# Slot-tag assignment for the value tiles of retention heads 1 to 3, amid interleaved output projections

A Trainium2 kernel in Tile, reviewed for correctness before it was run.

## The reference

~~~python
import math
import jax, jax.numpy as jnp
from jax import lax
import numpy as np
D_MODEL = 1024
BATCH = 1
SEQ = 512
DEPTH = 2
N_MIXERS = 2
EPS = 1e-6
BLOCK = 128
RET_HEADS = D_MODEL // 256
RET_DK = 256
RET_DV = 2 * RET_DK
RET_QK = RET_HEADS * RET_DK
RET_V = RET_HEADS * RET_DV
RET_IN = 2 * RET_QK + 2 * RET_V
ROPE_BASE = 10000.0
SB_HEADS = D_MODEL // 64
SB_DH = 64
SB_IN = 3 * SB_HEADS * SB_DH
D_FF = 2816
CONV_W = 3
kernel_name = "hybrid_retention_stickbreaking_convffn"
def _rmsnorm(x, g):
    xf = x.astype(jnp.float32)
    y = xf * lax.rsqrt(jnp.mean(xf * xf, axis=-1, keepdims=True) + EPS)
    return (y * g.astype(jnp.float32)).astype(x.dtype)
def _rotary(x, cos, sin):
    x1, x2 = jnp.split(x, 2, axis=-1)
    c = cos[None, :, None, :]
    s = sin[None, :, None, :]
    return jnp.concatenate([x1 * c - x2 * s, x1 * s + x2 * c], axis=-1)
def _retention(h, w_in, w_out):
    B_, S_, _ = h.shape
    nc = S_ // BLOCK
    proj = h @ w_in
    q, k, v, g = jnp.split(proj, [RET_QK, 2 * RET_QK, 2 * RET_QK + RET_V], axis=-1)
    pos = jnp.arange(S_, dtype=jnp.float32)
    inv_freq = ROPE_BASE ** (-jnp.arange(0, RET_DK, 2, dtype=jnp.float32) / RET_DK)
    ang = pos[:, None] * inv_freq[None, :]
    cos, sin = jnp.cos(ang), jnp.sin(ang)
    q = _rotary(q.reshape(B_, S_, RET_HEADS, RET_DK).astype(jnp.float32), cos, sin)
    k = _rotary(k.reshape(B_, S_, RET_HEADS, RET_DK).astype(jnp.float32), cos, sin) * (RET_DK ** -0.5)
    v = v.reshape(B_, S_, RET_HEADS, RET_DV).astype(jnp.float32)
    qc = q.transpose(0, 2, 1, 3).reshape(B_, RET_HEADS, nc, BLOCK, RET_DK)
    kc = k.transpose(0, 2, 1, 3).reshape(B_, RET_HEADS, nc, BLOCK, RET_DK)
    vc = v.transpose(0, 2, 1, 3).reshape(B_, RET_HEADS, nc, BLOCK, RET_DV)
    log_g = jnp.log(1.0 - 2.0 ** (-5.0 - jnp.arange(RET_HEADS, dtype=jnp.float32)))
    cpos = jnp.arange(BLOCK, dtype=jnp.float32)
    diff = cpos[:, None] - cpos[None, :]
    dmat = jnp.where(diff[None] >= 0,
                     jnp.exp(jnp.maximum(diff, 0.0)[None] * log_g[:, None, None]), 0.0)
    scores = jnp.einsum('bhncd,bhnkd->bhnck', qc, kc) * dmat[None, :, None]
    intra = jnp.einsum('bhnck,bhnke->bhnce', scores, vc)
    q_dec = qc * jnp.exp((cpos + 1.0)[None, :] * log_g[:, None])[None, :, None, :, None]
    k_dec = kc * jnp.exp((BLOCK - 1.0 - cpos)[None, :] * log_g[:, None])[None, :, None, :, None]
    chunk_decay = jnp.exp(BLOCK * log_g)[None, :, None, None]
    def step(state, xs):
        qd, kd, vv = xs
        out = jnp.einsum('bhcd,bhde->bhce', qd, state)
        state = chunk_decay * state + jnp.einsum('bhkd,bhke->bhde', kd, vv)
        return state, out
    state0 = jnp.zeros((B_, RET_HEADS, RET_DK, RET_DV), jnp.float32)
    _, cross = lax.scan(step, state0, (jnp.moveaxis(q_dec, 2, 0), jnp.moveaxis(k_dec, 2, 0),
                                       jnp.moveaxis(vc, 2, 0)))
    o = intra + jnp.moveaxis(cross, 0, 2)
    o = o.reshape(B_, RET_HEADS, S_, RET_DV)
    o = o * lax.rsqrt(jnp.mean(o * o, axis=-1, keepdims=True) + EPS)
    o = o.transpose(0, 2, 1, 3).reshape(B_, S_, RET_V)
    y = jax.nn.silu(g.astype(jnp.float32)) * o
    return y.astype(h.dtype) @ w_out
def _stick_breaking(h, w_in, w_out):
    B_, S_, _ = h.shape
    nb = S_ // BLOCK
    scale = 1.0 / math.sqrt(SB_DH)
    proj = h @ w_in
    q, k, v = jnp.split(proj, 3, axis=-1)
    to_heads = lambda a: a.reshape(B_, S_, SB_HEADS, SB_DH).transpose(0, 2, 1, 3).astype(jnp.float32)
    q, k, v = to_heads(q), to_heads(k), to_heads(v)
    outs = []
    for i in range(nb):
        qb = q[:, :, i * BLOCK:(i + 1) * BLOCK]
        t_pos = i * BLOCK + jnp.arange(BLOCK)
        kp = jnp.moveaxis(k[:, :, :(i + 1) * BLOCK].reshape(B_, SB_HEADS, i + 1, BLOCK, SB_DH), 2, 0)
        vp = jnp.moveaxis(v[:, :, :(i + 1) * BLOCK].reshape(B_, SB_HEADS, i + 1, BLOCK, SB_DH), 2, 0)
        def step(carry, xs, qb=qb, t_pos=t_pos):
            suffix, acc = carry
            kb, vb, j = xs
            z = jnp.einsum('bhqd,bhkd->bhqk', qb, kb) * scale
            s_pos = j * BLOCK + jnp.arange(BLOCK)
            mask = s_pos[None, :] < t_pos[:, None]
            log1m = jnp.where(mask, jax.nn.log_sigmoid(-z), 0.0)
            excl = lax.cumsum(log1m, axis=3, reverse=True) - log1m
            log_a = jax.nn.log_sigmoid(z) + excl + suffix[..., None]
            a = jnp.where(mask, jnp.exp(log_a), 0.0)
            acc = acc + jnp.einsum('bhqk,bhkd->bhqd', a, vb)
            suffix = suffix + jnp.sum(log1m, axis=3)
            return (suffix, acc), None
        init = (jnp.zeros((B_, SB_HEADS, BLOCK), jnp.float32),
                jnp.zeros((B_, SB_HEADS, BLOCK, SB_DH), jnp.float32))
        (_, acc), _ = lax.scan(step, init, (kp, vp, jnp.arange(i + 1)), reverse=True)
        outs.append(acc)
    o = jnp.concatenate(outs, axis=2)
    o = o.transpose(0, 2, 1, 3).reshape(B_, S_, SB_HEADS * SB_DH)
    return o.astype(h.dtype) @ w_out
def _conv_ffn(h, w_up, conv_w, conv_b, w_down):
    u = h @ w_up
    u = lax.conv_general_dilated(u, conv_w[:, None, :].astype(u.dtype), window_strides=(1,),
                                 padding=[(CONV_W - 1, 0)],
                                 dimension_numbers=('NWC', 'WIO', 'NWC'),
                                 feature_group_count=2 * D_FF) + conv_b
    gate, val = jnp.split(u, 2, axis=-1)
    return (jax.nn.silu(gate) * val) @ w_down
def setup_inputs(seed: int = 0) -> dict:
    key = jax.random.key(seed)
    ks = jax.random.split(key, 16)
    n_ret = (DEPTH + 1) // 2
    n_sb = DEPTH // 2
    nrm = lambda k, shape, fan_in: jax.random.normal(k, shape, jnp.float32) * fan_in ** -0.5
    gain = lambda k, shape: 1.0 + 0.02 * jax.random.normal(k, shape, jnp.float32)
    return {
        "x": jax.random.normal(ks[0], (BATCH, SEQ, D_MODEL), jnp.float32),
        "ret_norm": gain(ks[1], (n_ret, D_MODEL)),
        "ret_w_in": nrm(ks[2], (n_ret, D_MODEL, RET_IN), D_MODEL),
        "ret_w_out": nrm(ks[3], (n_ret, RET_V, D_MODEL), RET_V),
        "sb_norm": gain(ks[4], (n_sb, D_MODEL)),
        "sb_w_in": nrm(ks[5], (n_sb, D_MODEL, SB_IN), D_MODEL),
        "sb_w_out": nrm(ks[6], (n_sb, SB_HEADS * SB_DH, D_MODEL), SB_HEADS * SB_DH),
        "ffn_norm": gain(ks[7], (DEPTH, D_MODEL)),
        "ffn_w_up": nrm(ks[8], (DEPTH, D_MODEL, 2 * D_FF), D_MODEL),
        "ffn_conv_w": nrm(ks[9], (DEPTH, CONV_W, 2 * D_FF), CONV_W),
        "ffn_conv_b": 0.02 * jax.random.normal(ks[10], (DEPTH, 2 * D_FF), jnp.float32),
        "ffn_w_down": nrm(ks[11], (DEPTH, D_FF, D_MODEL), D_FF),
        "final_norm": gain(ks[12], (D_MODEL,)),
    }
def reference(x, ret_norm, ret_w_in, ret_w_out, sb_norm, sb_w_in, sb_w_out,
              ffn_norm, ffn_w_up, ffn_conv_w, ffn_conv_b, ffn_w_down, final_norm):
    for i in range(DEPTH):
        j = i // N_MIXERS
        if i % N_MIXERS == 0:
            x = x + _retention(_rmsnorm(x, ret_norm[j]), ret_w_in[j], ret_w_out[j])
        else:
            x = x + _stick_breaking(_rmsnorm(x, sb_norm[j]), sb_w_in[j], sb_w_out[j])
        x = x + _conv_ffn(_rmsnorm(x, ffn_norm[i]), ffn_w_up[i], ffn_conv_w[i],
                          ffn_conv_b[i], ffn_w_down[i])
    return _rmsnorm(x, final_norm)
_drawn_inputs = setup_inputs
def setup_inputs(seed=0):
    import zlib
    import numpy as np
    out = dict(_drawn_inputs(seed))
    spreads = {}
    factors = {'sb_norm': 5.093, 'ffn_norm': 3.006, 'ffn_conv_b': 3.062, 'final_norm': 2.89}
    for name, (base, spread) in spreads.items():
        noise = np.random.default_rng([zlib.crc32(name.encode()), seed]).standard_normal(out[name].shape)
        drawn = base * np.exp(spread * noise) if base else spread * noise
        out[name] = __import__('jax').numpy.asarray(drawn.astype(out[name].dtype))
    for name, factor in factors.items():
        out[name] = (out[name] * factor).astype(out[name].dtype)
    return out
~~~

## The kernel before

This version deadlocked:

~~~text
DeadlockException: Deadlock detected!
Tile dc_546_2703 (needed by I-2704, InstDMACopy from kernel.py::359) is waiting for a slot of tag 'dc' of pool 'ret_2' (bufs=1); all of that tag's slots are held by dc_403_1901.
Tile vv_540_2691 (needed by I-2693, InstTensorCopy from kernel.py::99) is waiting for a slot of tag 'vv' of pool 'ret_2' (bufs=6); all of that tag's slots are held by vv_387_1821, vv_388_1822, vv_389_1825, vv_390_1826, vv_391_1829, vv_392_1830.
Tile att_427_1994 (needed by I-1995, InstMatmult from kernel.py::114) is waiting for a slot of tag 'att' of pool 'pa_1' (bufs=4); all of that tag's slots are held by att_416_1942, att_419_1948, att_421_1962, att_424_1978.
Tile pp_417_1945 (needed by I-1946, InstTensorTensor from kernel.py::369) is waiting for a slot of tag 'pp' of pool 'ret_2' (bufs=7); all of that tag's slots are held by pp_334_1544, pp_406_1912, pp_407_1913, pp_410_1925, pp_411_1926, pp_414_1938, pp_415_1939.
Tile hi_461_2196 (needed by I-2199, InstTensorCopy from kernel.py::109) is waiting for a slot of tag 'hi' of pool 'wp' (bufs=4); all of that tag's slots are held by hi_444_2034, hi_447_2066, hi_450_2098, hi_458_2164.
Tile raw_488_2325 (needed by I-2328, InstDMACopy from kernel.py::108) is waiting for a slot of tag 'raw' of pool 'wp' (bufs=3); all of that tag's slots are held by raw_460_2195, raw_463_2227, raw_474_2283.
If the tiles on a line above must be live at the same time, raise bufs= for their tag or give some of them another tag.
[cut]
~~~

~~~python
from contextlib import ExitStack
import numpy as np
import concourse.bass as bass
import concourse.tile as tile
from concourse import mybir
from concourse._compat import with_exitstack
F32 = mybir.dt.float32
F32R = mybir.dt.float32r
AF = mybir.ActivationFunctionType
ALU = mybir.AluOpType
AX = mybir.AxisListType
P = 128
D = 1024
S = 512
KD = D // P
NT = S // P
EPS = 1e-6
RH, DK, DV = 4, 256, 512
SBH, DH = 16, 64
NPAIR = SBH // 2
DFF = 2816
NF = DFF // P
CH = 1024
STAGES = (((0, 8), (8, 16), (16, 22)), ((0, 8), (8, 14), (14, 18)))
FAST = (2, 2)
TAIL = 18
Q = S // 2
HALF = S // 2
ORDER = (
    ("fg", 0, 1), ("fqk", 0, 1), ("fv", 0, 2), ("fg", 1, 1), ("fqk", 1, 1), ("fg", 2, 1), ("fqk", 2, 1),
    ("fv3", 0, 1), ("fg", 3, 1), *((f"fast{l}_{s}", 0, 2) for l in range(2) for s in range(FAST[l])),
)
SUMS = {n for n, _, _ in ORDER}
WARM = 4
FILL = (4, 2, 4, 2, 4, 2, 2, 2)
class Kernel:
    def __init__(self, ctx, tc, t):
        self.tc, self.nc, self.t = tc, tc.nc, t
        self.const = ctx.enter_context(tc.tile_pool(name="const", bufs=1))
        self.wp = ctx.enter_context(tc.tile_pool(name="wp", bufs=1))
        self.ap = ctx.enter_context(tc.tile_pool(name="ap", bufs=1))
        self.dp = ctx.enter_context(tc.tile_pool(name="dp", bufs=1, space=bass.MemoryType.DRAM))
        self.ps = ctx.enter_context(tc.tile_pool(name="ps", bufs=1, space=bass.MemoryType.PSUM))
        self.n = 0
        self.pp = self.xpool = None
        self.tiles = dict.fromkeys(("raw", "hi", "lo"), 0)
        self.att_pool()
        self.phase("ret")
        self.operands()
    def att_pool(self):
        self.pa = self.tc.tile_pool(name=self.name("pa"), bufs=1, space=bass.MemoryType.PSUM, reuse_waits="tile")
        self.pt = self.pa.__enter__()
    def phase(self, which):
        if self.pp is not None:
            self.pp.__exit__(None, None, None)
            self.pp = None
        if which:
            self.now = which
            self.pp = self.tc.tile_pool(name=self.name(which), bufs=1, reuse_waits="tile")
            self.ph = self.pp.__enter__()
    def operands(self, open=True):
        if self.xpool is not None:
            self.xpool.__exit__(None, None, None)
        if open:
            self.xpool = self.tc.tile_pool(name=self.name("xs"), bufs=1, side="right", reuse_waits="tile")
            self.xp = self.xpool.__enter__()
    def swap_pool(self):
        self.pa.__exit__(None, None, None)
        self.att_pool()
    def name(self, s):
        self.n += 1
        return f"{s}_{self.n}"
    BUFS = {"tt": 8, "rr": 2}
    OPERANDS = {"xh": 8, "xl": 8, "xo": 8}
    PHASE = {"qk": 8, "vv": 6, "vr": 4, "tl": 1, "yy": 12, "pp": 7, "tr": 2, "dc": 1, "ar": 2, "oh": 5, "ol": 5,
             "sq": 2, "sk": 4, "hl": 1, "bt": 2, "at": 2, "oo": 8, "sv": 8}
    def sb(self, tag, cols=S, dt=F32):
        pool, bufs = (self.ap, self.BUFS) if tag in self.BUFS else (self.xp, self.OPERANDS) if tag in self.OPERANDS else (self.ph, self.PHASE)
        return pool.tile([P, cols], dt, tag=tag, bufs=bufs[tag], name=self.name(tag))
    RING = {"raw": (3, 2), "hi": (4, 1), "lo": (4, 1)}
    def ring(self, tag, dt):
        a, b = self.RING[tag]
        i = self.tiles[tag]
        self.tiles[tag] = (i + 1) % (a if self.now == "ret" else a + b)
        pool, tag, n = (self.wp, tag, a) if i < a else (self.ph, tag + "+", b)
        return pool.tile([P, CH], dt, tag=tag, bufs=n, name=self.name(tag[:3]))
    def acc(self, cols=S):
        return self.ps.tile([P, cols], F32, tag="acc", bufs=3, name=self.name("acc"))
    def att(self, cols=S):
        return self.pt.tile([P, cols], F32, tag="att", bufs=4, name=self.name("att"))
    def psum(self, tag, bufs):
        return self.pt.tile([P, S], F32, tag=tag, bufs=bufs, name=self.name(tag))
    def one(self, cols=S):
        return self.pt.tile([P, cols], F32, tag="one", bufs=1, name=self.name("one"))
    def split(self, src, tag, cols=S, scale=None):
        nc = self.nc
        hi, lo = self.sb(tag[0], cols, F32R), self.sb(tag[1], cols, F32R)
        if scale is None:
            nc.scalar.copy(hi, src)
            nc.vector.tensor_sub(lo, src, hi.bitcast(F32))
        else:
            nc.scalar.activation(hi, src, AF.Copy, scale=scale)
            nc.vector.scalar_tensor_tensor(lo, src, scale, hi.bitcast(F32), op0=ALU.mult, op1=ALU.subtract)
        return hi, lo
    def chunk(self, c, cols=CH):
        nc = self.nc
        raw, hi, lo = (self.ring(*x)[:, :cols] for x in (("raw", F32), ("hi", F32R), ("lo", F32R)))
        nc.sync.dma_start(raw, c)
        nc.scalar.copy(hi, raw)
        nc.vector.tensor_sub(lo, raw, hi.bitcast(F32))
        return hi, lo
    def mm3(self, out, a, b, start, stop):
        mm = self.nc.tensor.matmul
        mm(out, a[0], b[0], start=start, stop=False)
        mm(out, a[0], b[1], start=False, stop=False)
        mm(out, a[1], b[0], start=False, stop=stop)
    def wchunk(self, name, i, cols=CH):
        return self.chunk(self.t[name][i][:, :cols], cols)
    def first4(self, name, load=False):
        ps = [self.att() for _ in range(4)]
        for k in range(KD):
            w = self.wchunk(name, k, S)
            if load:
                self.nc.sync.dma_start(self.x[k], self.t["xT"][k])
                self.norm_split(k, 0, ("yy", "yy") if k < 6 else ("vr", "vr"))
                self.norm_sum(k)
            if k == (KD - 1 if load else KD // 2):
                self.r = self.rsqrt(self.sq, D, "rr")
            for m in range(4):
                c = slice(m * P, (m + 1) * P)
                self.mm3(ps[m], (w[0][:, c], w[1][:, c]), self.xs[k], k == 0, k == KD - 1)
        return ps
    def proj(self, w, xs, out=None):
        ps = self.acc() if out is None else out
        n = len(xs)
        for k in range(n):
            c = slice(k * P, (k + 1) * P)
            self.mm3(ps, (w[0][:, c], w[1][:, c]), xs[k], k == 0, k == n - 1)
        return ps
    def out_proj(self, name, base, ys, last):
        for _ in self.out_proj_steps(name, base, ys, last):
            pass
    def out_proj_steps(self, name, base, ys, last):
        n = len(ys)
        for c in range(4):
            w = self.wchunk(name, base + c, n * 256)
            for mm in range(2):
                ps = self.acc()
                for k in range(n):
                    s = slice(k * 256 + mm * P, k * 256 + mm * P + P)
                    self.mm3(ps, (w[0][:, s], w[1][:, s]), ys[k], k == 0, k == n - 1)
                    yield
                self.add_to_x(2 * c + mm, ps, last)
    def add_to_x(self, m, ps, last):
        self.nc.vector.tensor_add(self.x[m], self.x[m], ps)
        if last is not None:
            self.norm_split(m, last)
            self.norm_sum(m)
    def norm_split(self, m, which, tags=("xh", "xl")):
        if m == 0:
            self.xs = []
        g = self.vec[:, which * KD + m : which * KD + m + 1]
        self.xs.append(self.split(self.x[m], tags, scale=g))
    def norm_sum(self, m):
        nc = self.nc
        if m == 0:
            self.sq = self.sb("rr")
            nc.scalar.activation(self.sq, self.x[0], AF.Square)
        else:
            q = self.sb("tt")
            nc.scalar.activation(q, self.x[m], AF.Square)
            nc.vector.tensor_add(self.sq, self.sq, q)
    def rsqrt(self, sq, n, tag):
        nc = self.nc
        hl = self.split(sq, ("tt", "tt"))
        ps = self.one()
        for i in range(2):
            nc.tensor.matmul(ps, self.ones, hl[i], start=i == 0, stop=i == 1)
        rt = self.sb("tt")
        nc.scalar.activation(rt, ps, AF.Sqrt, scale=1.0 / n, bias=self.eps)
        r = self.sb(tag)
        nc.vector.reciprocal(r, rt)
        return r
    def token_major_r(self):
        nc = self.nc
        d = self.sb("tt")
        d3 = d.rearrange("p (a b) -> p a b", a=NT)
        for i in range(NT):
            nc.vector.tensor_mul(d3[:, i], self.r[:, i * P : (i + 1) * P], self.ident)
        rc = self.const.tile([P, NT], F32, tag="rc", bufs=2, name=self.name("rc"))
        nc.vector.tensor_reduce(rc, d3, axis=AX.X, op=ALU.add)
        return rc
    def setup(self):
        nc, t = self.nc, self.t
        c = lambda n, cols, dt=F32: self.const.tile([P, cols], dt, name=n)
        self.vec = c("vec", t["vec"].shape[1])
        nc.scalar.dma_start(self.vec[:, : 5 * KD], t["vec"][:, : 5 * KD])
        self.x = [c(f"x{m}", S) for m in range(KD)]
        self.ones = c("ones", P, F32R)
        nc.vector.memset(self.ones.bitcast(F32), 1.0)
        self.eps = c("eps", 1)
        nc.vector.memset(self.eps, EPS)
        nc.scalar.activation(c("table", 1), self.eps, AF.Sqrt)
        self.gate = c("gate", 1)
        self.diag = c("diag", S)
        nc.vector.memset(self.diag, 0.0)
        warm = self.one()
        for i in range(WARM):
            nc.tensor.matmul(warm[:, :HALF], self.ones.bitcast(F32), self.diag[:, :HALF], start=i == 0, stop=i == WARM - 1)
        self.ident = self.diag[:, S - P :]
        nc.gpsimd.affine_select(
            out=self.ident, in_=self.ident, compare_op=ALU.not_equal, fill=1.0, base=0,
            pattern=[[-1, P]], channel_multiplier=1,
        )
    T3, T1, T2, T4, X21, X22, X11 = range(7)
    def seven(self, name, i, product, add, x, z, n=1):
        w = [[self.t[name][c][q] for c in range(i, i + n)] for q in range(4)]
        s1, s2, s3, s4 = ([self.sums[name][c][q] for c in range(i, i + n)] for q in range(4))
        product(x, w[0], self.X11, True)
        add(0, 0, x, 1, True)
        product(z, s1, self.T1, True)
        add(1, 1, z, -1, True)
        product(x, s2, self.T2, False)
        add(0, 1, x, 1, True)
        y = [self.acc() for _ in range(2)]
        product(y, w[1], self.X21, True)
        add(0, 0, y, 1, False)
        product(x, s3, self.T3, False)
        add(1, 1, x, -1, False)
        product(z, s4, self.X22, False)
        add(0, 1, z, 1, False)
        product(x, w[3], self.T4, False)
        add(1, 0, x, -1, True)
    def feature_rows(self, name, i, ops, x, z, add):
        cols = 2 * len(ops) * P
        def product(to, w, n, start):
            w = self.chunk(w[0], cols)
            for p in range(2):
                self.quarter(to[p], w, p, ops, n, start)
        self.seven(name, i, product, add, x, z)
    def feature_tiles(self, name, i):
        nc = self.nc
        out = [self.sb("tt") for _ in range(4)]
        def add(row, half, of, sign, first):
            for p in range(2):
                to = out[2 * p + row][:, half * Q : half * Q + Q]
                if first:
                    nc.scalar.activation(to, of[p][:, :Q], AF.Copy, scale=float(sign))
                else:
                    (nc.vector.tensor_add if sign > 0 else nc.vector.tensor_sub)(to, to, of[p][:, :Q])
        x, z = ([self.att() for _ in range(2)] for _ in range(2))
        self.feature_rows(name, i, self.ops, x, z, add)
        return out
    def token_rows(self, name, i, n, cols, out):
        nc = self.nc
        def product(to, w, q, start):
            for c, chunk in enumerate(w):
                w = self.chunk(chunk)
                nk = CH // cols
                for a in range(2):
                    for k in range(nk):
                        o = slice(q * Q + a * P, q * Q + a * P + P)
                        op, b = [x[:, o] for x in self.ops[c * nk + k]], [x[:, k * cols : (k + 1) * cols] for x in w]
                        for j, (ai, bi) in enumerate(((0, 0), (0, 1), (1, 0))):
                            nc.tensor.matmul(
                                to[a][:, :cols], op[ai], b[bi], start=start and c + k + j == 0,
                                stop=c == n - 1 and k == nk - 1 and j == 2, skip_group_check=not start,
                            )
        def add(row, half, of, sign, first):
            for a in range(2):
                to, ps = out[row][2 * half + a], of[a][:, :cols]
                if first:
                    nc.scalar.activation(to, ps, AF.Copy, scale=float(sign))
                else:
                    (nc.vector.tensor_add if sign > 0 else nc.vector.tensor_sub)(to, to, ps)
        x, z = ([self.att() for _ in range(2)] for _ in range(2))
        self.seven(name, i, product, add, x, z, n)
    def weight_sums(self):
        nc, tc, t = self.nc, self.tc, self.t
        self.sums = {n: {} for n in SUMS}
        gate = nc.gpsimd.tensor_copy(self.gate, self.x[KD - 1][:, :1])
        with tc.issue_after(getattr(gate, "ins", gate)):
            for name, first, n in ORDER:
                w, cs = t[name], range(first, first + n)
                cols = w.shape[3]
                d = {
                    c: [
                        self.dp.tile([P, cols + 16], F32, tag=f"{name}_{c}_{i}", bufs=1, name=self.name("sum"))[:, :cols]
                        for i in range(4)
                    ]
                    for c in cs
                }
                self.sums[name].update(d)
                s = lambda c, i: d[c][i]
                for to, of in ((0, 2), (2, 0), (0, 3), (2, 2), (1, -1), (1, 0), (3, -2), (3, 1)):
                    for c in cs:
                        if (to, of) in ((0, 3), (2, 2), (1, 0), (3, 1)):
                            nc.gpsimd.dma_start(s(c, to), w[c][of], accum_op=ALU.add)
                        else:
                            nc.gpsimd.dma_start(s(c, to), w[c][of] if of >= 0 else s(c, -1 - of))
    def rope(self, p1, p2, cos, sin, tail, own=False):
        nc = self.nc
        a, e, b = (self.sb("tt") for _ in range(3))
        f = p2 if own else self.sb("tt")
        nc.vector.tensor_mul(a, p1, cos)
        nc.vector.tensor_mul(e, p1, sin)
        nc.vector.tensor_mul(b, p2, sin)
        nc.vector.tensor_mul(f, p2, cos)
        nc.vector.tensor_sub(a, a, b)
        nc.vector.tensor_add(e, e, f)
        out = [self.split(a, ("qk", "qk")), self.split(e, ("qk", "qk"))]
        for x, y in zip(tail, (a, e)):
            nc.scalar.copy(x, y[:, S - P :])
        return out
    def ret_qk(self, h, first):
        tail = self.sb("tl")
        tail = [tail[:, i * P : (i + 1) * P] for i in range(4)]
        cos, sin = (self.cos, self.sin) if h else first[4:]
        x = first[:4] if h == 0 else self.feature_tiles("fqk", h - 1)
        return *(self.rope(*x[2 * i : 2 * i + 2], cos, sin, tail[2 * i : 2 * i + 2], h > 0) for i in range(2)), tail
    def ret_v0(self):
        w = [self.wchunk("rv", c) for c in range(4)]
        out, rc = [], self.token_major_r()
        for i in range(NT):
            ps = self.acc()
            for k in range(KD):
                hl = [x[:, (k % 2) * S : (k % 2 + 1) * S] for x in w[k // 2]]
                xs = [x[:, i * P : (i + 1) * P] for x in self.xs[k]]
                self.mm3(ps, xs, hl, k == 0, k == KD - 1)
            if i < NT - 1:
                out.append(self.split(ps, ("vv", "vv"), scale=rc[:, i : i + 1]))
            else:
                out.append([self.sb("vr")])
                self.nc.scalar.activation(out[i][0], ps, AF.Copy, scale=rc[:, i : i + 1])
        return out
    def ret_split(self, v):
        return [self.split(x, ("vv", "vv")) for x in v[:-1]] + [v[-1:]]
    def ret_operands(self):
        nc, self.ops = self.nc, []
        for j in range(KD // 2):
            x = [self.sb("tt") for _ in range(4)]
            for i in range(2):
                k = 2 * j + i
                nc.vector.scalar_tensor_tensor(x[i], self.x[k], self.vec[:, k : k + 1], self.r, op0=ALU.mult, op1=ALU.mult)
            (x11, x12), (x21, x22), (t3, t1), (t2, t4) = ((a[:, :Q], a[:, Q:]) for a in x)
            nc.vector.tensor_sub(t1, x11, x12)
            nc.vector.tensor_sub(t3, x22, x12)
            nc.vector.scalar_tensor_tensor(t2, t1, -1.0, x22, op0=ALU.mult, op1=ALU.subtract)
            nc.vector.scalar_tensor_tensor(t4, t2, -1.0, x21, op0=ALU.mult, op1=ALU.subtract)
            hi, lo = (self.sb("xo", 7 * Q, F32R) for _ in range(2))
            for i, a in enumerate((x[2], x[3], x[1], x11)):
                c = slice(2 * i * Q, min(2 * i + 2, 7) * Q)
                nc.scalar.copy(hi[:, c], a)
                nc.vector.tensor_sub(lo[:, c], a, hi[:, c].bitcast(F32))
            self.ops.append((hi, lo))
    def ret_scores(self, h, q, k, tail):
        nc = self.nc
        dec = self.sb("dc", S + P)
        nc.sync.dma_start(dec, self.t["decay"][h])
        out = []
        for j in range(NT):
            lo = min(j * P, S - 256)
            n = S - lo
            ps = self.att()
            if j == NT - 1:
                for i in range(2):
                    nc.tensor.matmul(ps[:, :P], tail[2 + i], tail[i], start=i == 0, stop=i == 1)
                pj = self.sb("pp")
                nc.vector.tensor_mul(pj[:, :P], ps[:, :P], dec[:, P : 2 * P])
                out.append((S - P, P, [pj[:, :P]]))
                break
            for i in range(2):
                a = [x[:, j * P : (j + 1) * P] for x in k[i]]
                self.mm3(ps[:, :n], a, [x[:, lo:] for x in q[i]], i == 0, i == 1)
            pj = self.sb("tt")
            nc.vector.tensor_mul(pj[:, :n], ps[:, :n], dec[:, P - j * P + lo : P - j * P + lo + n])
            hi, lw = self.sb("pp", S, F32R), self.sb("pp", S, F32R)
            nc.scalar.copy(hi[:, :n], pj[:, :n])
            nc.vector.tensor_sub(lw[:, :n], pj[:, :n], hi[:, :n].bitcast(F32))
            out.append((lo, n, (hi[:, :n], lw[:, :n])))
        return out
    def ret_av(self, v, p):
        nc = self.nc
        os, s = [], self.sb("rr")
        for m in range(4):
            o = self.att()
            for j, (lo, n, pj) in enumerate(p):
                a = [x[:, m * P : (m + 1) * P] for x in v[j]]
                if j < NT - 1:
                    self.mm3(o[:, lo:], a, pj, j == 0, False)
                else:
                    nc.tensor.matmul(o[:, lo:], a[0], pj[0], start=False, stop=True)
            os.append(self.sb("yy"))
            nc.scalar.copy(os[m], o)
            if m == 0:
                nc.scalar.activation(s, o, AF.Square)
            else:
                q = self.sb("tt")
                nc.scalar.activation(q, o, AF.Square)
                nc.vector.tensor_add(s, s, q)
        r = self.rsqrt(s, DV, "tt")
        for o in os:
            nc.vector.tensor_mul(o, o, r)
        return os
    def ret_y(self, h, os):
        nc = self.nc
        out = []
        for g, o in zip(self.feature_tiles("fg", h), os):
            nc.scalar.activation(g, g, AF.Silu)
            nc.vector.tensor_mul(g, g, o)
            out.append(self.split(g, ("yy", "yy") if h < RH - 1 else ("qk", "qk")))
        return out
    def retention(self):
        nc, t = self.nc, self.t
        first = self.first4("rfirst", load=True)
        self.cos, self.sin = self.sb("tr"), self.sb("tr")
        nc.sync.dma_start(self.cos, t["cos"])
        nc.sync.dma_start(self.sin, t["sin"])
        nc.sync.dma_start(self.vec[:, 5 * KD :], t["vec"][:, 5 * KD :])
        for x in (self.cos, self.sin):
            first.append(self.sb("pp"))
            nc.vector.tensor_mul(first[-1], x, self.r)
        self.weight_sums()
        def out_proj(steps, n):
            for _ in range(8 * n):
                next(steps, None)
        def out_steps(h, y, last=None):
            return self.out_proj_steps("rout", 4 * h, y, last)
        qk = self.ret_qk(0, first)
        v = self.ret_v0()
        self.ret_operands()
        y = self.ret_y(0, self.ret_av(v, self.ret_scores(0, *qk)))
        qk = self.ret_qk(1, None)
        steps = out_steps(0, y)
        out_proj(steps, 2)
        v = [[self.sb(tag) for _ in range(NT)] for tag in ("pp", "vr")]
        self.token_rows("fv", 0, 2, S, v)
        v1 = self.ret_split(v[0])
        out_proj(steps, 2)
        y = self.ret_y(1, self.ret_av(v1, self.ret_scores(1, *qk)))
        steps = out_steps(1, y)
        out_proj(steps, 1)
        qk = self.ret_qk(2, None)
        out_proj(steps, 3)
        v1 = self.ret_split(v[1])
        y = self.ret_y(2, self.ret_av(v1, self.ret_scores(2, *qk)))
        steps = out_steps(2, y)
        out_proj(steps, 1)
        qk = self.ret_qk(3, None)
        out_proj(steps, 1)
        v = [self.sb("pp") for _ in range(NT)]
        self.token_rows("fv3", 0, 1, HALF, [[x[:, r * HALF : (r + 1) * HALF] for x in v] for r in range(2)])
        v1 = self.ret_split(v)
        out_proj(steps, 1)
        y = self.ret_y(3, self.ret_av(v1, self.ret_scores(3, *qk)))
        out_proj(steps, 1)
        self.operands()
        for _ in out_steps(3, y, 1):
            pass
    def up(self, l, f, ps=None):
        nc = self.nc
        if ps is None:
            ps = self.proj(self.wchunk(f"up{l}", f - 2 - 2 * (f // NF)), self.xs)
        u, c = self.sb("tt"), self.sb("tt")
        b = 5 * KD + (l * 2 * NF + f) * 4
        w = [self.vec[:, b + i : b + i + 1] for i in range(4)]
        nc.vector.tensor_mul(u, ps, self.r)
        nc.scalar.activation(c, u, AF.Identity, scale=w[2], bias=w[3])
        for i in (1, 2):
            nc.vector.scalar_tensor_tensor(c[:, i:], u[:, : S - i], w[2 - i], c[:, i:], op0=ALU.mult, op1=ALU.add)
        return c
    def ffn_act(self, l, f, ps):
        nc = self.nc
        g, v = self.up(l, f, ps[0]), self.up(l, NF + f, ps[1])
        nc.scalar.activation(g, g, AF.Silu)
        if f % 2 == 0:
            self.pair = self.sb("ar", 8 * Q)
        y = self.pair[:, 6 * Q :] if f % 2 == 0 else self.pair[:, 4 * Q : 6 * Q]
        nc.vector.tensor_mul(y, g, v)
        if f >= STAGES[l][FAST[l] - 1][1]:
            if f % 2 == 0:
                self.two = self.sb("oh", 7 * Q, F32R), self.sb("ol", 7 * Q, F32R)
            hi, lo = [x[:, f % 2 * S : (f % 2 + 1) * S] for x in self.two]
            nc.scalar.copy(hi, y)
            nc.vector.tensor_sub(lo, y, hi.bitcast(F32))
            return hi, lo
        if f % 2 == 0:
            return None
        part = lambda i, n=1: self.pair[:, i * Q : (i + n) * Q]
        two = lambda x: x.rearrange("p (a q) -> p a q", a=2)
        x12 = part(7)
        nc.vector.tensor_sub(two(part(self.T3, 2)), two(part(self.X22, 2)), x12[:, None].broadcast_to([P, 2, Q]))
        nc.vector.scalar_tensor_tensor(part(self.T2), part(self.T1), -1.0, part(self.X22), op0=ALU.mult, op1=ALU.subtract)
        nc.vector.scalar_tensor_tensor(part(self.T4), part(self.T2), -1.0, part(self.X21), op0=ALU.mult, op1=ALU.subtract)
        hi, lo = self.sb("oh", 7 * Q, F32R), self.sb("ol", 7 * Q, F32R)
        nc.scalar.copy(hi, part(0, 7))
        nc.vector.tensor_sub(lo, part(0, 7), hi.bitcast(F32))
        return hi, lo
    def down(self, l, a, s, last):
        lo, hi = STAGES[l][s]
        for m in range(KD):
            w = self.wchunk(f"down{l}_{s}", m, (hi - lo) * P)
            self.add_to_x(m, self.proj(w, a[lo:hi]), last)
    def quarter(self, out, w, p, ops, n, start):
        mm, nk = self.nc.tensor.matmul, len(ops)
        for k, op in enumerate(ops):
            c, o = slice((nk * p + k) * P, (nk * p + k + 1) * P), slice(n * Q, (n + 1) * Q)
            a, b = [x[:, c] for x in w], [x[:, o] for x in op]
            for i, (ai, bi) in enumerate(((0, 0), (0, 1), (1, 0))):
                mm(out[:, :Q], a[ai], b[bi], start=start and k + i == 0, stop=k == nk - 1 and i == 2,
                   skip_group_check=not start)
    def fast_down(self, l, s, ops, half):
        nc = self.nc
        def add(row, half_t, of, sign, first):
            for p in range(2):
                x = self.x[4 * half + 2 * p + row][:, half_t * Q : half_t * Q + Q]
                (nc.vector.tensor_add if sign > 0 else nc.vector.tensor_sub)(x, x, of[p][:, :Q])
        x, z = ([self.psum(tag, 2) for _ in range(2)] for tag in "xz")
        self.feature_rows(f"fast{l}_{s}", half, ops, x, z, add)
    def ffn(self, l, last):
        a, s = [], 0
        first = self.first4(f"ufirst{l}")
        self.phase("ffn")
        for f in range(NF):
            a.append(self.ffn_act(l, f, first[2 * f : 2 * f + 2] if f < 2 else (None, None)))
            if f == 1:
                self.swap_pool()
            if s < 2 and f == STAGES[l][s][1] + 1:
                lo, hi = STAGES[l][s]
                for half in range(2):
                    self.fast_down(l, s, a[lo + 1 : hi : 2], half)
                s += 1
        self.swap_pool()
        self.down(l, a, s, last)
        if last is not None:
            self.phase("sb")
        return a
    def sb_qk(self, p, out, first=None):
        nc = self.nc
        heads = [[], []]
        for i in range(2):
            if first:
                ps = first[i]
            else:
                w = self.wchunk("sqk", 2 * p + i - 4)
                ps = self.acc()
                for k in range(KD):
                    c = slice(k * P, (k + 1) * P)
                    self.mm3(ps, (w[0][:, c], w[1][:, c]), self.xs[k], k == 0, k == KD - 1)
                    yield
            x = self.sb("tt")
            nc.vector.tensor_mul(x, ps, self.r)
            hl = self.sb("hl", 2 * S, F32R)
            nc.scalar.copy(hl[:, :S], x)
            nc.vector.tensor_sub(hl[:, S:], x, hl[:, :S].bitcast(F32))
            move = lambda to, of: nc.gpsimd.dma_start(to, of)
            if i == 0:
                q = self.sb("sq", 2 * S, F32R)
                for e in range(2):
                    own = slice(e * DH, e * DH + DH)
                    for a in range(2):
                        move(q[a * DH : a * DH + DH, e * S : e * S + S], hl[own, a * S : a * S + S])
                    heads[e].append(q[:, e * S : e * S + S])
            else:
                for e in range(2):
                    k = self.sb("sk", 2 * S, F32R)
                    for a in range(2):
                        move(k[a * DH : a * DH + DH], hl[e * DH : e * DH + DH])
                    heads[e] += [k[:, :S], k[:, S:]]
        out.append(heads)
    def sb_v(self, c, out):
        w = [self.wchunk("sv", 2 * c + a) for a in range(2)]
        for i in range(NT):
            if c % 2 == 0:
                out.append(self.sb("sv"))
            ps = self.acc()[:, :HALF]
            for k in range(KD):
                s = slice(k % 4 * HALF, k % 4 * HALF + HALF)
                xs = [x[:, i * P : (i + 1) * P] for x in self.xs[k]]
                self.mm3(ps, xs, [x[:, s] for x in w[k // 4]], k == 0, k == KD - 1)
                if k % 2:
                    yield
            v = out[c // 2 * NT + i][:, c % 2 * HALF : (c % 2 + 1) * HALF]
            self.nc.scalar.activation(v, ps, AF.Copy, scale=self.rc[:, i : i + 1])
    def sb_weights(self, qk, i, e):
        nc = self.nc
        n = (i + 1) * P
        nz = max(n, 256)
        q, kh, kl = qk[e]
        z = self.psum("z", 2)
        for m, k in enumerate((kh, kl)):
            nc.tensor.matmul(z[:, :nz], q[:, i * P : (i + 1) * P], k[:, :nz], start=m == 0, stop=m == 1)
        sg, bt = self.sg[i][e], self.sb("bt")
        nc.scalar.activation(sg[:, :n], z[:, :n], AF.Sigmoid, scale=-0.125)
        nc.scalar.activation(bt[:, :n], z[:, :n], AF.Sigmoid, scale=0.125)
        nc.vector.tensor_tensor_scan(
            sg[:, :n][:, ::-1], sg[:, :n][:, ::-1], self.diag[:, S - n :][:, ::-1],
            0.0, op0=ALU.mult, op1=ALU.max,
        )
        nc.vector.tensor_mul(bt[:, :n], bt[:, :n], sg[:, 1 : n + 1])
        return bt
    ROW = S - P
    def sb_transpose(self, i, bt, aT):
        nc = self.nc
        n = (i + 1) * P
        tp = self.psum("tp", 2)
        for j in range(i + 1):
            nc.tensor.transpose(tp[:, j * P : (j + 1) * P], bt[:, j * P : (j + 1) * P], self.ident)
        to = aT[:, i * P : i * P + (i + 1) * self.ROW].rearrange("p (j q) -> p j q", q=self.ROW)[:, :, :P]
        nc.vector.tensor_copy(to, tp[:, :n].rearrange("p (j q) -> p j q", q=P))
    def sb_av(self, o, p, v, aT):
        for j in range(NT):
            for e in range(2):
                h = (2 * p + e) % 8
                self.nc.tensor.matmul(
                    o[e * DH : (e + 1) * DH, j * P :], v[p // 4 * NT + j][:, h * DH : (h + 1) * DH],
                    aT[e][:, j * (P + self.ROW) : j * self.ROW + S], start=j == 0, stop=j == NT - 1, skip_group_check=True,
                )
    def stick_breaking(self):
        nc = self.nc
        first = self.first4("sfirst")
        qk, v, os = [], [], []
        self.rc = self.token_major_r()
        self.sg = [[self.ph.tile([P, (i + 1) * P + 1], F32, name=f"sg{i}{e}") for e in range(2)] for i in range(NT)]
        for i in range(NT):
            for e in range(2):
                nc.gpsimd.memset(self.sg[i][e][:, (i + 1) * P :], 0.0)
        for p in range(2):
            for _ in self.sb_qk(p, qk, first[2 * p : 2 * p + 2]):
                pass
        for _ in self.sb_v(0, v):
            pass
        self.swap_pool()
        steps = [(p, i, e) for p in range(NPAIR) for i in reversed(range(NT)) for e in range(2)]
        wt, fill = {}, iter(())
        for t in range(len(steps) + 2):
            if t < len(steps):
                p, i, e = steps[t]
                if t % 8 == 0:
                    for _ in fill:
                        pass
                    fill, rate = self.sb_fill(p, qk, v, os), FILL[p]
                wt[t] = self.sb_weights(qk[p], i, e)
            for _ in range(rate):
                next(fill, None)
            if t % 8 == 1 and t > 8:
                o = self.one()
                self.sb_av(o, t // 8 - 1, v, aT)
                os.append(self.split(o, ("oo", "oo") if len(os) < 4 else ("xh", "xl")))
            if 1 <= t <= len(steps):
                if t % 8 == 1:
                    aT = [self.sb("at", (NT + 1) * self.ROW) for _ in range(2)]
                self.sb_transpose(steps[t - 1][1], wt.pop(t - 1), aT[steps[t - 1][2]])
        for _ in fill:
            pass
        self.swap_pool()
        self.out_proj("sout3", 0, os[4:7], None)
        w = self.wchunk("sout1", 0)
        for m in range(KD):
            ps = self.acc()
            c = slice(m * P, (m + 1) * P)
            self.mm3(ps, (w[0][:, c], w[1][:, c]), os[7], True, True)
            self.add_to_x(m, ps, 3)
    def sb_fill(self, p, qk, v, os):
        if p < 6 and p % 2 == 0:
            yield from self.sb_v(p // 2 + 1, v)
        if p < 6:
            yield from self.sb_qk(p + 2, qk)
        if p == 6:
            self.sout = self.out_proj_steps("sout", 0, os[:4], None)
        if p >= 6:
            for _ in range(16 if p == 6 else 99):
                if next(self.sout, 0) == 0:
                    break
                yield
    def final(self, a):
        w = [self.wchunk("tail", c) for c in range(NF - TAIL)]
        sq, os = self.sb("rr"), [self.ring("raw", F32).rearrange("p (m s) -> p m s", m=2) for _ in range(3)]
        os += [self.sb("xh").rearrange("p (m s) -> p m s", m=1) for _ in range(2)]
        done = iter(())
        for half in range(2):
            c, squares = slice(half * HALF, (half + 1) * HALF), [sq]
            for m in range(KD):
                self.final_sum(m, c, a, w, squares, os)
                next(done, None)
            done = self.final_norm(c, squares, os)
        for _ in done:
            pass
    def final_sum(self, m, c, a, w, squares, os):
        nc = self.nc
        ps, x = self.att(), self.x[m][:, c]
        n = NF - TAIL
        for k in range(n):
            s = slice((m % 2 * n + k) * P, (m % 2 * n + k + 1) * P)
            self.mm3(ps[:, c], [x[:, s] for x in w[m // 2]], [x[:, c] for x in a[TAIL + k]], k == 0, k == n - 1)
        nc.vector.tensor_add(x, x, ps[:, c])
        q = self.sb("tt") if m else squares[0]
        nc.scalar.activation(q[:, c], x, AF.Square)
        if 0 < m < KD - 2:
            nc.vector.tensor_add(squares[0][:, c], squares[0][:, c], q[:, c])
        elif m:
            squares.append(q)
        if m:
            self.final_gain(m - 1, c, os)
    def final_gain(self, m, c, os):
        o = os[m // 2][:, m % 2, c] if m < KD - 2 else os[m - 3][:, 0, c]
        g = self.vec[:, 4 * KD + m : 4 * KD + m + 1]
        self.nc.scalar.activation(o, self.x[m][:, c], AF.Copy, scale=g)
    def final_norm(self, c, squares, os):
        nc = self.nc
        stat = self.acc()
        for i, q in enumerate(squares):
            nc.tensor.matmul(
                stat[:, c], self.ones.bitcast(F32), q[:, c], start=i == 0, stop=i == len(squares) - 1
            )
        r = self.sb("tt")
        nc.scalar.activation(r[:, c], stat[:, c], AF.Sqrt, scale=1.0 / D, bias=self.eps)
        nc.vector.reciprocal(r[:, c], r[:, c])
        self.final_gain(KD - 1, c, os)
        yield
        m = 0
        for i, o in enumerate(os):
            n = o.shape[1]
            o = o[:, :, c]
            nc.vector.tensor_mul(o, o, r[:, None, c].broadcast_to([P, n, HALF]))
            eng = nc.sync if i % 2 else nc.scalar
            eng.dma_start(self.t["out"][:, m : m + n, c], o)
            m += n
            yield
    def run(self):
        self.setup()
        self.retention()
        self.ffn(0, 2)
        self.stick_breaking()
        self.final(self.ffn(1, None))
        self.pa.__exit__(None, None, None)
        self.phase(None)
        self.operands(False)
@with_exitstack
def hybrid_trunk_kernel(ctx: ExitStack, tc: tile.TileContext, t):
    Kernel(ctx, tc, t).run()
def _rows(w, nk, cols):
    k, m = w.shape
    return w.reshape(nk, P, m // cols, cols).transpose(2, 1, 0, 3).reshape(m // cols, P, nk * cols)
def _blocks(w, nk, cols):
    return np.concatenate([_rows(w[i : i + nk * P], nk, cols) for i in range(0, w.shape[0], nk * P)])
def _token_major(w):
    return np.concatenate(
        [
            w[:, c * S : (c + 1) * S].reshape(4, 2, P, S).transpose(0, 2, 1, 3).reshape(4, P, 2 * S)
            for c in range(w.shape[1] // S)
        ]
    )
def _quarters(w, nk):
    n = w.shape[1] // (4 * P)
    w = w.reshape(nk, 2, P, n, 2, 2, P)
    return w.transpose(3, 5, 1, 2, 4, 0, 6).reshape(n, 4, P, 2 * nk * P)
def _token_quarters(w):
    cols = w.shape[1] // 2
    nk = CH // cols
    w = w.reshape(KD // 2 // nk, nk, 2, P, 2, cols)
    return w.transpose(0, 4, 2, 3, 1, 5).reshape(-1, 4, P, CH)
def _columns(v):
    return np.asarray(v).reshape(-1, P).T
def _layout(x, ret_norm, ret_w_in, ret_w_out, sb_norm, sb_w_in, sb_w_out,
            ffn_norm, ffn_w_up, ffn_conv_w, ffn_conv_b, ffn_w_down, final_norm):
    f = np.float32
    a = {}
    a["xT"] = x[0].T.reshape(KD, P, S)
    taps = np.concatenate([ffn_conv_w, ffn_conv_b[:, None]], axis=1)
    taps = taps.reshape(2, 4, 2 * NF, P).transpose(3, 0, 2, 1).reshape(P, -1)
    norms = [_columns(v) for v in (ret_norm[0], ffn_norm[0], ffn_norm[0], sb_norm[0], ffn_norm[1], final_norm)]
    a["vec"] = np.concatenate([norms[0], norms[1], norms[3], norms[4], norms[5], taps], axis=1)
    w = ret_w_in[0]
    q, k = w[:, : RH * DK], w[:, RH * DK : 2 * RH * DK]
    v, g = w[:, 2 * RH * DK : 2 * RH * DK + RH * DV], w[:, 2 * RH * DK + RH * DV :]
    qk = np.concatenate([np.concatenate([m[:, h * DK : (h + 1) * DK] for m in (q, k)], 1) for h in range(RH)], 1)
    a["rfirst"] = qk[:, :S].reshape(KD, P, S)
    a["fqk"], a["fg"], a["rv"] = _quarters(qk[:, S:], KD // 2), _quarters(g, KD // 2), _token_major(v[:, :DV])
    a["fv"], a["fv3"] = _token_quarters(v[:, DV : 3 * DV]), _token_quarters(v[:, 3 * DV :])
    a["rout"] = _blocks(ret_w_out[0], 4, 256)
    w = sb_w_in[0]
    q, k, v = w[:, :D], w[:, D : 2 * D], w[:, 2 * D :]
    qk = np.concatenate([np.concatenate([m[:, p * P : (p + 1) * P] for m in (q, k)], 1) for p in range(NPAIR)], 1)
    a["sfirst"] = qk[:, :S].reshape(KD, P, S)
    a["sqk"] = _rows(qk[:, S:], KD, P)
    a["sv"] = v.reshape(2, 4, P, 4, HALF).transpose(3, 0, 2, 1, 4).reshape(8, P, CH)
    w = sb_w_out[0]
    a["sout"], a["sout3"], a["sout1"] = _rows(w[:512], 4, 256), _rows(w[512:896], 3, 256), w[None, 896:]
    for l in range(2):
        g, v = ffn_w_up[l][:, :DFF], ffn_w_up[l][:, DFF:]
        first = [m[:, f * P : (f + 1) * P] for f in range(2) for m in (g, v)]
        a[f"ufirst{l}"] = np.concatenate(first, 1).reshape(KD, P, S)
        a[f"up{l}"] = _rows(np.concatenate([g[:, 2 * P :], v[:, 2 * P :]], 1), KD, P)
        for s, (lo, hi) in enumerate(STAGES[l]):
            w = ffn_w_down[l][lo * P : hi * P]
            if s < FAST[l]:
                a[f"fast{l}_{s}"] = _quarters(w, (hi - lo) // 2)
            else:
                a[f"down{l}_{s}"] = _rows(w, hi - lo, P)
    n = NF - TAIL
    w = ffn_w_down[1][TAIL * P :].reshape(n, P, n, KD // n, P)
    a["tail"] = w.transpose(2, 1, 3, 0, 4).reshape(n, P, CH)
    freq = np.power(f(10000.0), -np.arange(0, DK, 2, dtype=f) / f(DK)).astype(f)
    ang = (freq[:, None] * np.arange(S, dtype=f)[None, :]).astype(f)
    a["cos"], a["sin"] = np.cos(ang), np.sin(ang)
    log_g = np.log(f(1.0) - np.exp2(f(-5.0) - np.arange(RH, dtype=f))).astype(f)
    diff = np.arange(-P, S, dtype=f)[None, :] - np.arange(P, dtype=f)[:, None]
    dec = np.exp(np.maximum(diff, f(0.0))[None] * log_g[:, None, None]) * f(DK**-0.5)
    a["decay"] = np.where(diff[None] >= 0, dec, f(0.0)).astype(f)
    return {n: np.ascontiguousarray(m, dtype=f) for n, m in a.items()}
def kernel(**inputs):
    import concourse.bacc as _bacc
    from concourse.bass_utils import run_bass_kernel_spmd as _run
    nc = _bacc.Bacc("TRN2", target_bir_lowering=False, num_devices=1, dynamic_dma_scratch_size=1024)
    arrays = _layout(**{k: np.asarray(v) for k, v in inputs.items()})
    t = {n: nc.dram_tensor(f"in_{n}", a.shape, F32, kind="ExternalInput").ap() for n, a in arrays.items()}
    t["out"] = nc.dram_tensor("out_0", (P, KD, S), F32, kind="ExternalOutput").ap()
    with tile.TileContext(nc) as tc:
        hybrid_trunk_kernel(tc, t)
    r = _run(nc, [{f"in_{n}": a for n, a in arrays.items()}], core_ids=[0])
    got = r.results[0]["out_0"]
    return np.ascontiguousarray(got.transpose(2, 1, 0)).reshape(1, S, D)
~~~

## The change

The retention phase computes the value tiles of heads 1 and 2 together in `token_rows`, and those of head 3 in a later call. The last value tile of each head stays unsplit and alive until `ret_av`, while `ret_scores` wants all seven `pp` slots. The change moves that long-lived tile of head 1 into the `yy` tag and head 3's four tiles into `vr`. All seven `pp` slots are then free for the scores, and pool sizes do not grow.

~~~diff
--- before.py
+++ after.py
@@ -432,9 +432,9 @@
         y = self.ret_y(0, self.ret_av(v, self.ret_scores(0, *qk)))
         qk = self.ret_qk(1, None)
         steps = out_steps(0, y)
         out_proj(steps, 2)
-        v = [[self.sb(tag) for _ in range(NT)] for tag in ("pp", "vr")]
+        v = [[self.sb(tag) for tag in tags] for tags in (("pp", "pp", "pp", "yy"), ("vr",) * NT)]
         self.token_rows("fv", 0, 2, S, v)
         v1 = self.ret_split(v[0])
         out_proj(steps, 2)
         y = self.ret_y(1, self.ret_av(v1, self.ret_scores(1, *qk)))
@@ -447,9 +447,9 @@
         steps = out_steps(2, y)
         out_proj(steps, 1)
         qk = self.ret_qk(3, None)
         out_proj(steps, 1)
-        v = [self.sb("pp") for _ in range(NT)]
+        v = [self.sb("vr") for _ in range(NT)]
         self.token_rows("fv3", 0, 1, HALF, [[x[:, r * HALF : (r + 1) * HALF] for x in v] for r in range(2)])
         v1 = self.ret_split(v)
         out_proj(steps, 1)
         y = self.ret_y(3, self.ret_av(v1, self.ret_scores(3, *qk)))
~~~

## The check

The check is the build for the chip, then a run in the instruction-level simulator with its race detector on. The run must end, and the outputs must be finite and agree with the reference within bounds. The ways it can end:

A. it passes
B. a data race: two accesses to the same memory (SBUF, PSUM or DRAM) that nothing orders, a PSUM bank conflict among them
C. a semaphore race: a wait that different increments can meet, or an increment or clear that is not ordered with a wait and can change what the wait sees
D. deadlock or hang: instructions wait on each other for ever, whether the build finds the cycle, the simulator stops, or the run times out
E. NaN or inf turns up in an output or on the way
F. wrong values: finite, but they differ from the reference by more than the check allows
G. a read of memory that was never written or still holds another tile's data, or an access out of bounds
H. the build refuses the kernel: no space, an operand or instruction that the hardware rules do not allow, or a check of the builder such as low-precision accumulation
I. the chip stops the program with an error

## The review, before the run

**What the change must cure.** Before it, `pp_334` (the unsplit `v[0][3]`) plus six score tiles filled all seven `pp` slots, so the tile for `j == NT - 1` had none. The question is whether each tag's live count now stays within its slots in emission order. If it does, the earliest unfinished instruction can always proceed.

**pp (7).** `cos*r` and `sin*r` die in `ret_qk(0)`. Head 0 uses 7. Then `v[0][:3]` uses 3, which die at `ret_split(v[0])` before `ret_scores(1)`. Heads 1, 2 and 3 then use 7 each. Safe.

**yy (12).**
- The twelve `xs` tiles die in `ret_v0`.
- `os` (4) plus `y` (8) makes 12.
- The new `v[0][3]` is first written when only the 8 tiles of head 0's `y` are live, giving 9.
- In `ret_av(1)` it sits beside 4 `os`, giving 5. It dies before `ret_y(1)` builds its 8.
- Head 3's `os` (4) beside head 2's unfinished `y` (8) makes 12. Head 3's own `y` goes to `qk`.

Safe.

**vr (4).** Four tiles for `xs[6:8]`, one for head 0's last tile, four for `v[1]`, which die by `ret_av(2)`, then four for head 3. Safe.

**vv, qk, tl, dc.** Each head's tiles die before the next head's are written. Safe.

**acc (3).** A suspended `out_proj_steps` holds one accumulator, and `seven` takes two. That is exactly 3. Safe.

**Space.** Tags, counts and the 512-column fp32 size are unchanged, so the footprint does not move.

**Layout.** `token_rows` fills every `v` tile: whole tiles for `fv`, two 256-column halves for `fv3`. No unwritten columns remain.

**Seven-product algebra.** Expanding `seven` with the sums from `weight_sums` gives `A11X11+A12X21`, `A11X12+A12X22`, `A21X11+A22X21` and `A21X12+A22X22`. Correct. It reads partial sums between accumulating matmuls. The Trainium skill's "PSUM — Partial Sum Buffer" page permits this when the read is synchronised, and Tile orders the accesses.

**Races.** All tiles come from Tile pools, and the DRAM sums are Tile tiles too. No hand-written waits exist.

**Least trusted place: the generator `out_proj_steps`, as `retention` drives it.** Its inner loop ends in `yield`. Only after the `k` loop comes `self.add_to_x(2 * c + mm, ps, last)`.

With `n = 4` there are 4 × 2 × 4 = 32 yields. The helper advances it with `for _ in range(8 * n): next(steps, None)`:
- Head 0: 2 + 2 calls' worth, 32 `next`s.
- Head 1: 1 + 3, 32 `next`s.
- Head 2: 1 + 1 + 1 + 1, 32 `next`s.

The 32nd `next` stops at the 32nd `yield`, after the matmuls for `c = 3, mm = 1, k = 3`. The final `add_to_x(7, ps, None)` needs a 33rd. None comes: `steps` is rebound to the next head's generator, or left behind after head 2, and nothing drains it. Earlier suspensions do no harm, because the next `next` performs the pending add.

So `x[7]` never receives the projections of heads 0, 1 and 2. Head 3 is drained by `for _ in out_steps(3, y, 1)` and is complete. The lost accumulators are written and never read, which no slot or race check objects to.

**Size of the error.** `y` is `silu(g)` times a unit-rms `o`, about 0.6 rms, and `ret_w_out` preserves scale. Three of four heads missing is an error near 0.5 per element in 128 of 1024 features, with `x` near 1. That is roughly 15% of the residual's norm going into the first FFN, and it spreads to every feature. It is finite and far beyond rounding.

Later phases do not use the changed tags. `sb_fill` drains its own generator with a limit of 99, so it does not share the flaw.

Chances: A 3%, B 2%, C 1%, D 7%, E 1%, F 83%, G 1%, H 2%, I 0%.

Forecast: F

## The result

The version gave wrong values.

~~~text
output 0 (1, 512, 1024): relative error 4.504e-01 (under 2e-2 is asked for); farthest at (0, 132, 404): 2.6927616596221924 for -5.722982406616211
~~~

## The repair

A later version passed the same check. Against the failing version:

~~~diff
--- before.py
+++ after.py
@@ -149,8 +149,10 @@
                 for k in range(n):
                     s = slice(k * 256 + mm * P, k * 256 + mm * P + P)
                     self.mm3(ps, (w[0][:, s], w[1][:, s]), ys[k], k == 0, k == n - 1)
-                    yield
+                    if k < n - 1:
+                        yield
                 self.add_to_x(2 * c + mm, ps, last)
+                yield
     def add_to_x(self, m, ps, last):
         self.nc.vector.tensor_add(self.x[m], self.x[m], ps)
         if last is not None:
~~~

## Why

**The fault.** It lies in how `out_proj_steps` yields and in how often `retention` advances it. In the failing version the `k` loop ends in a bare `yield`, and the add comes only after that loop:

`self.add_to_x(2 * c + mm, ps, last)`

So a block's add is emitted by the `next` that follows the block's last matmul, not by the `next` that issues that matmul.

**The count.** With `n = 4` inputs, one generator yields 4 × 2 × 4 = 32 times. `retention` advances it through `for _ in range(8 * n): next(steps, None)`, with these arguments:

- head 0: 2 and 2, so 32 `next` calls;
- head 1: 1 and 3, so 32;
- head 2: 1, 1, 1 and 1, so 32.

The 32nd `next` stops at the 32nd yield, just after the matmuls of `c = 3`, `mm = 1`, `k = 3`. The add for `m = 7` needs a 33rd call.

That call never comes. After heads 0 and 1, `steps` is bound to a new generator, and the old one is dropped at its yield. Head 2's generator is left where it stopped.

All other blocks get their add, because the next `next` performs it. Head 3 is complete, because `for _ in out_steps(3, y, 1)` runs its generator to the end.

**How the message comes about.** `x[7]`, features 896 to 1023, lacks the output projections of heads 0, 1 and 2. It still holds the loaded input plus head 3, so every value is finite. The three lost accumulators are written and never read, so nothing in the build or the race detector had to object.

The gap enters the FFN's norm and projections and spreads to all features. The farthest element reported is at feature 404, which is in block 3, so the loss had indeed spread beyond block 7.

**The repair.** `if k < n - 1:` removes the yield after the last matmul, and a new `yield` follows `add_to_x`. Each block still yields `n` times, so each of `retention`'s generators still yields 32 times and the interleaving counts stay valid. The 32nd `next` now issues the last matmuls and the add, then stops.

This cures the fault: the missing adds are emitted, and no bound or check was loosened. The second edit keeps the count of yields. Dropping the last yield alone would leave 24 yields, and 32 `next(steps, None)` calls would also finish the generator, but with a different pace (not run).

The repair diff has no other lines, and the repaired version passed, so this place is the cause.

**What has nothing to do with it.** The tag changes to `pp`, `yy` and `vr` decide which slots the value tiles take, and so what waits for what, but not whether an add is emitted. The failing version built and ran to its output, so the deadlock was gone. The same `yield` and the same counts stood in the deadlocked version, which never got as far as values. `sb_fill` (over its calls for `p` of 6 and 7) and the method `self.out_proj`, which is not the local helper of the same name in `retention`, run their generators to the end and lost nothing.

**Not settled.** No run compared intermediate tensors. The size 4.504e-01 is not derived here; only its cause follows from the code and the repair.

## On a chip

The fault would do the same harm on a chip: the three adds into `x[7]` are never emitted as instructions, so the chip would return the same kind of finite wrong output without an error. This rests on the code alone.

## The review in hindsight

The review was right in letter and cause. The deciding step was to count yields against `next` calls: "The 32nd `next` stops at the 32nd `yield`", followed by "The final `add_to_x(7, ps, None)` needs a 33rd." It looked beyond the changed lines to a generator that the diff does not touch, and it checked per head whether anything drains it. It also separated head 3, whose loop runs to the end, and `sb_fill`, which drains its own.

Its slot counts for `pp`, `yy`, `vr` and `acc` were borne out in so far as the version built and ran. The figure of roughly 15% was for the residual entering the first FFN, not for the final output, so the measured 4.504e-01 does not contradict it. No real flaw shows.

## What to carry to other kernels

When a Python generator emits instructions and a caller advances it a fixed number of times, count the `next` calls against the yields, and look at what stands after the last yield. Code there needs one more call, and a dropped generator loses it silently. Put the yield after the work that completes a unit, or drain the generator before rebinding its name. When a change removes a deadlock, review the whole path again, because faults in values could not show before.
